# A change to a kernel

A Trainium2 kernel in Tile. Each change is traced through the code before it is run; then its result is given, and at the end why.

## The inputs

From the reference program:

~~~python
D_MODEL = 2048
BATCH = 1
SEQ = 256
DEPTH = 1
HEAD_DIM = 128
N_HEADS_SB = (D_MODEL // HEAD_DIM) // 2
N_HEADS_DSA = (D_MODEL // HEAD_DIM) - N_HEADS_SB
SB_WIDTH = N_HEADS_SB * HEAD_DIM
DSA_WIDTH = N_HEADS_DSA * HEAD_DIM
IDX_HEADS = 16
IDX_DIM = 64
TOPK_MAX = 256
ROPE_THETA = 500000.0
ROPE_FRACTION = 4
D_FF = 5504
CONV_WIDTH = 3
Q_BLOCK = 128
EPS = 1e-6
NEG_BIG = -1e30
COL_SIZES = (
    SB_WIDTH, SB_WIDTH, SB_WIDTH,
    DSA_WIDTH, HEAD_DIM, HEAD_DIM,
    IDX_HEADS * IDX_DIM, IDX_DIM,
    IDX_HEADS,
)
IN_COLS = sum(COL_SIZES)
SPLIT_POINTS = tuple(int(v) for v in np.cumsum(COL_SIZES)[:-1])
_first_inputs = first_inputs
_narrow_inputs = first_inputs
DEPTH_2 = 2
CHUNK = 64
A_HEADS = 6
A_DIM = A_HEADS * HEAD_DIM
B_HEADS = 6
B_Q_LORA = 512
B_KV_LORA = 256
B_NOPE = 128
B_ROPE = 64
B_V = 128
B_DIM = B_HEADS * B_V
ROPE_THETA_2 = 10000.0
C_HEADS = 4
C_QK = 64
C_V = 2 * C_QK
C_DIM = C_HEADS * C_V
REL_BUCKETS = 32
REL_MAX_DIST = 128
def setup_inputs(seed=0):
    out = dict(first_inputs(seed))
    for name, value in second_inputs(seed + 1).items():
        if name != "x":
            out[name + "_2"] = value
    return out
def setup_inputs(seed=0):
    import zlib
    import numpy as np
    out = dict(_drawn_inputs(seed))
    spreads = {}
    factors = {'norm_g_2': 8.0,
     'b_forget_2': 4.833,
     'mla_q_norm_g_2': 8.0,
     'w_uq_2': 4.701,
     'mla_kv_norm_g_2': 8.0,
     'w_ukv_2': 3.452,
     'lambda_q1_2': 8.0,
     'lambda_k1_2': 8.0,
     'lambda_q2_2': 64.0,
     'lambda_k2_2': 64.0,
     'diff_subln_g_2': 8.0,
     'rel_bias_2': 2.907,
     'final_norm_g_2': 8.795}
    for name, (base, spread) in spreads.items():
        noise = np.random.default_rng([zlib.crc32(name.encode()), seed]).standard_normal(out[name].shape)
        drawn = base * np.exp(spread * noise) if base else spread * noise
        out[name] = __import__('jax').numpy.asarray(drawn.astype(out[name].dtype))
    for name, factor in factors.items():
        out[name] = (out[name] * factor).astype(out[name].dtype)
    return out
~~~

## The kernel

This version passes the check below. Parts that the changes do not touch are left out, as marked.

~~~python
import math
from collections import deque
import numpy as np
import concourse.bass as bass
import concourse.tile as tile
from concourse import mybir
from concourse._compat import with_exitstack
F32 = mybir.dt.float32
F32R = mybir.dt.float32r
I32 = mybir.dt.int32
AF = mybir.ActivationFunctionType
ALU = mybir.AluOpType
AX = mybir.AxisListType
D = 2048
T = 256
P = 128
KD = D // P
# ... lines 18 to 29 left out
for _n in IN_SIZES:
    IN_OFF.append(IN_OFF[-1] + _n)
(O_AQ, O_AK, O_AV, O_AF, O_AG, O_CQ, O_CKV, O_KR, O_BG, O_DQ, O_DK, O_DV, O_DG, NIN2) = IN_OFF
COLUMNS = (
    ("c", 16), ("norm1_g", 16), ("b_ada", 96), ("sb_norm_g", 8), ("dsa_norm_g", 8), ("norm2_g", 16), ("final_norm_g", 16), ("norm_g_2", 32),
    ("mla_q_norm_g_2", 8), ("mla_kv_norm_g_2", 4), ("diff_subln_g_2", 2), ("final_norm_g_2", 16), ("conv_w0", 86), ("conv_w1", 86), ("conv_w2", 86), ("conv_b", 86),
)
TWO_PI = 2.0 * math.pi
# ... lines 38 to 54 stand in the diff
LEAD_IN, LEAD_FF = 4, 9
T5_AT = 180
def _t5_bucket(rel):
    n = np.abs(rel)
    base = np.where(rel > 0, 16, 0)
# ... lines 60 to 62 left out
def _constants():
    cols = []
    def put(name, a):
        full = np.zeros((P, a.shape[1]), np.float32)
# ... lines 67 to 86 left out
    def freq(width, rot, theta):
        half = rot // 2
        f = (np.float64(theta) ** (-np.arange(half) / half)).astype(np.float32)
        col, sign = np.zeros((P, 1), np.float32), np.zeros((P, 1), np.float32)
# ... lines 91 to 107 left out
class Lane:
    def __init__(self, psum, pool, n):
        self.psum, self.pool, self.n = psum, pool, n
    def ps(self, which, shape):
        return self.psum.tile(shape, F32, tag=f"l{self.n}{which}", name=f"l{self.n}{which}")
    def sb(self, tag, shape, dt=F32):
        return self.pool.tile(shape, dt, tag=f"l{self.n}_{tag}", name=f"l{self.n}_{tag}")
class Side:
    def __init__(self, lanes):
        self.lanes = lanes
        self.run = [None] * len(lanes)
        self.wait = deque()
        self.fresh = 0
        self.mid = [None] * len(lanes)
        self.tick = 0
        self.next = {}
        self.shut = ()
        self.open = {}
    def spawn(self, group, fn, after=()):
        self.open[group] = self.open.get(group, 0) + 1
        if group == "ada":
            self.wait.appendleft((group, fn, after))
        else:
            self.wait.append((group, fn, after))
    def pick(self, n):
        for j, (group, fn, after) in enumerate(self.wait):
            if self.tick >= self.next.get(group, 0) and not any(self.open.get(a, 0) for a in after):
                self.next[group] = self.tick + GAP.get(group, 0)
                del self.wait[j]
# ... lines 137 to 159 left out
        self.shut = lanes
        while any(self.run[n] is not None for n in lanes):
# ... lines 162 to 164 left out
    def late(self):
        for n in range(len(self.lanes)):
            while self.run[n] is not None and self.mid[n]:
                self.mid[n] = None
                self.resume(n)
    def drain(self, *groups):
        while any(self.open.get(g, 0) for g in groups):
            self.late()
            self.advance()
        self.late()
    def drain_all(self):
        while any(r is not None for r in self.run) or self.wait:
# ... lines 177 to 192 stand in the diff
        for kc, n in [(sum(k for k, _, _ in self.parts), T)] if whole else [(k, n) for k, n, _ in self.parts]:
            out.append((raw[:, at : at + kc * n].rearrange("p (k n) -> p k n", n=n), split[:, k0 : k0 + kc, :n]))
            at, k0 = at + kc * n, k0 + kc
        return out
@with_exitstack
def kernel_body(ctx, tc, I, out, plan):
    nc = tc.nc
    cst = I["constants"]
    PE, ACT, DVE = nc.tensor, nc.scalar, nc.vector
    cp = ctx.enter_context(tc.tile_pool(name="cp", bufs=1))
    sp = ctx.enter_context(tc.tile_pool(name="sp", bufs=1))
    wp = ctx.enter_context(tc.tile_pool(name="wp", bufs=1))
    lp = ctx.enter_context(tc.tile_pool(name="lp", bufs=1))
    dp = ctx.enter_context(tc.tile_pool(name="dp", bufs=1, space=bass.MemoryType.DRAM))
    pp = ctx.enter_context(tc.tile_pool(name="pp", bufs=1, space=bass.MemoryType.PSUM))
    ctx.enter_context(tc.manual_schedule())
    side = Side([Lane(pp, lp, n) for n in range(LANES)])
    XT = cp.tile([P, KD, T], F32, name="XT")
    def slot(tag, name):
        return sp.tile([P, 2, T], F32, tag=tag if isinstance(tag, str) else f"s{tag}", name=name)
    class Act:
        def __init__(self, letter, first=0, shift=0):
            self.letter, self.first, self.shift, self.t = letter, first, shift, {}
# ... lines 216 to 220 left out
        def H(self, k):
            return self.both(k)[:, 0, :]
        def L(self, k):
            return self.both(k)[:, 1, :]
    def b2(t, n=2):
        return t.unsqueeze(1).broadcast_to([t.shape[0], n, t.shape[1]])
    def ring(name, shape=(P, 2, T)):
        return lp.tile(list(shape), F32, tag="w", bufs=3, name=name)
    def const(name, tag=None, rows=P, eng=nc.gpsimd):
        o, n = CST[name]
# ... lines 231 to 239 stand in the diff
    kcol = cp.tile([P, 4], F32, name="kcol")
    DVE.memset(kcol[:, 0:1], 1.0)
    DVE.memset(kcol[:, 1:2], math.pi / 2)
    DVE.memset(kcol[:, 2:3], EPS)
    ONE, HALFPI, EPSC = kcol[:, 0:1], kcol[:, 1:2], kcol[:, 2:3]
    def split(dst, src, scale=None):
        h, l = dst
        ACT.activation(h, src, AF.Copy) if scale is None else ACT.activation(h, src, AF.Identity, scale=scale)
        if scale is None:
            DVE.tensor_tensor(l, src, h.bitcast(F32), ALU.subtract)
        else:
            DVE.scalar_tensor_tensor(l, src, scale, h.bitcast(F32), op0=ALU.mult, op1=ALU.subtract)
    def rsqrt(L, dst, ms, n, pre=None, w=T):
        er = L.sb("t1" if w == T else "rs1", [P, 2, w])
        e, r = er[:, 0], er[:, 1]
        if pre is not None:
            t = L.sb("t3", [P, w])
            DVE.tensor_tensor(t, ms, pre, ALU.mult)
            ms = t
        ACT.activation(r, ms, AF.Ln, scale=1.0 / n, bias=EPSC)
        DVE.tensor_scalar(e, ms, -0.5 / n, -0.5 * EPS, op0=ALU.mult, op1=ALU.add)
        ACT.activation(r, r, AF.Exp, scale=-0.5)
        DVE.tensor_tensor(e, e, r, ALU.mult)
        DVE.tensor_tensor(e, e, r, ALU.mult)
        DVE.scalar_tensor_tensor(dst, e, 1.5, r, op0=ALU.add, op1=ALU.mult)
    PC = cp.tile([P, sum(n for _, n in COLUMNS) - KD], F32, name="PC")
    nc.gpsimd.dma_start(PC, I["columns"][:, KD:])
    pcol = {name: sum(w for _, w in COLUMNS[1:j]) for j, (name, _) in enumerate(COLUMNS)}
    def col(name, j, n=1):
        o = pcol[name] + j
        return PC[:, o : o + n]
    for j in range(0, KD, 4):
        nc.sync.dma_start(XT[:, j : j + 4, :], I["x"][:, j : j + 4, :])
    posi = sp.tile([P, T], I32, tag="m3l", name="posi")
# ... lines 274 to 280 stand in the diff
        n = sum(kc * w for kc, w, _ in parts)
        w = I["weights"]
        nc.sync.dma_start(dst[:, :n], bass.AP(tensor=w.tensor, offset=w.offset + taken, ap=[[n, P], [1, n]]))
        plan.append((taken, n, parts))
        taken += P * n
    BLOCKS = [(f"k{k0}", k0 * P, D + k0 * P, (k1 - k0) * P) for k0, k1 in zip(ADA_PARTS, ADA_PARTS[1:])]
# ... lines 287 to 295 stand in the diff
        lo = o0 - o0 % w
        return t[:, lo : lo + 2 * w].rearrange("p (h c) -> p h c", h=2)[:, :, o0 - lo : o0 - lo + n]
    def ada_rows(acc, left, right, start=True, stop=True):
        w = right.shape[1] // 4
        for q in range(4):
            PE.matmul(acc[32 * q : 32 * q + 32, :], left.broadcast_to([P, 32]), right[:, q * w : (q + 1) * w], start=start, stop=stop,
                      tile_position=(0, 32 * q))
    def ada_finish(L, blk, acc):
        yield True
        nj = blk[3] // T
        sb = L.sb("t1", [P, nj * P])
        ACT.copy(sb, acc)
        yield
        yield
        ps = L.ps("b", [P, nj, P])
        for j in range(nj):
            PE.transpose(ps[:, j, :], sb[:, j * P : (j + 1) * P], ident)
        yield True
        dst, bias = (ada_view(t, blk[1] // P, blk[2] // P, 2 * nj).rearrange("p h (a j) -> p h a j", j=nj) for t in (MOD, col("b_ada", 0, 96)))
        src = ps.rearrange("p j (h a r) -> p h a j r", h=2, a=2)[:, :, :, :, 0]
        for h in range(2):
# ... lines 317 to 339 stand in the diff
        while ada_fifo and ada_fifo[0][3] + 1 <= ada["tick"]:
            (blk, engine), k, raw, _ = ada_fifo[0]
            if engine == "P":
                if ada["busy"] is None and k == 0:
# ... lines 344 to 373 stand in the diff
        ada["tick"] += 1
        ada_eat()
        side.advance()
        ada_fetch(n)
    def ada_until(*blocks):
        while any(b not in ada_done for b in blocks):
            due = any(p[0][0] in blocks for p in ada_plan)
            ada_tick(2 if due and ada["credit"] <= 0 else 0)
            side.late()
    def mod(part, m):
        return MOD[:, part * 16 + m : part * 16 + m + 1]
    steps = []
    def mm_feature(ps, act, ks, n, first, last):
# ... lines 387 to 397 left out
    def mm_halves(ps, act, ks, first, last):
        def go(wh, wl):
            order = [(j, m) for m in range(2) for j in range(len(ks))] if last else [(j, m) for j in range(len(ks)) for m in range(2)]
            for j, m in order:
                msl = slice(m * P, (m + 1) * P)
                end = last and j == len(ks) - 1
# ... lines 404 to 406 left out
    def mm_token(ps, act, ks, n, first, last):
# ... lines 408 to 416 left out
    def unit(loads, n, ks, act, evac, token=False, pre=None, kc=4, koff=0, pre_at=0, delay=0, halves=None):
        ps = [None]
        pieces = [ks[i : i + kc] for i in range(0, len(ks), kc)]
        for i, pk in enumerate(pieces):
            first, last = i == 0, i == len(pieces) - 1
            parts = [(len(pk), n, [(o, w, name, row + (pk[0] - koff) * P, c) for o, w, name, row, c in loads])]
            if halves:
                core = mm_halves(ps, act, pk, first, last)
            elif token:
                core = mm_token(ps, act, pk, n, first, last)
            else:
                core = mm_feature(ps, act, pk, n, first, last)
            def mm(wh, wl, first=first, core=core):
                if first and halves:
                    ps[0] = [pp.tile([P, 2, T], F32, tag=tag, bufs=2 if tag == "mm" else 1, name=tag) for tag in halves]
                elif first:
                    ps[0] = pp.tile([P, 2, T], F32, tag="mm", bufs=2, name="mm")
                core(wh, wl)
            steps.append(Step(parts, mm, (lambda: evac(ps[0])) if last else None, pre if i == pre_at else None, delay))
    def mat(name, c0, n, row=0):
        return [(0, n, name, row, c0)]
    G = {}
    HALF = (Act("m", 0, 4), Act("a", 0, 0))
    MIX, H2 = Act("m"), Act("a")
    free = deque()
    def mix_pair(i):
        for k in (2 * i, 2 * i + 1):
            if k not in MIX.t:
                MIX.t[k] = sp.tile([P, 2, T], F32R, tag=free.popleft(), name=f"mix{k}")
    RS1 = cp.tile([P, T], F32, tag="RSa", name="RS1")
# ... lines 447 to 460 stand in the diff
        PE.matmul(ps, ones, acc[:, 1, :], start=False, stop=True)
# ... lines 462 to 468 stand in the diff
        magic = 12582912.0
        DVE.tensor_scalar(g, f, 1.0 / TWO_PI, magic, op0=ALU.mult, op1=ALU.add)
        DVE.tensor_scalar(g, g, magic, None, op0=ALU.subtract)
        c1 = 6.28125
        c2 = float(np.float32(np.round((TWO_PI - c1) * 2**21) / 2**21))
# ... lines 474 to 479 stand in the diff
        ACT.activation(g, f, AF.Abs)
        for j in range(2):
            ACT.activation(COS1[:, j, :], g[:, j, :], AF.Sin, bias=HALFPI, scale=-1.0)
            ACT.activation(SIN1[:, j, :], f[:, j, :], AF.Sin)
        for j in range(2):
            DVE.tensor_scalar(SIN1[:, j, :], SIN1[:, j, :], freq[:, 2 + j : 3 + j], None, op0=ALU.mult)
        ACT.preload_act_table_set(LN_SET)
        yield
    def h_tile(act, k, RS, a, sh, pool=False):
        t = ring("ht", (P, T))
# ... lines 490 to 494 left out
        b = mod(sh, k)
        ACT.activation(act.H(k), t, AF.Identity, bias=b)
        DVE.scalar_tensor_tensor(act.L(k), t, b, act.H(k).bitcast(F32), op0=ALU.add, op1=ALU.subtract)
    def acol(dst, lo, n, part, gname):
        DVE.scalar_tensor_tensor(dst[:, lo : lo + n], MOD[:, part * 16 + lo : part * 16 + lo + n], 1.0, col(gname, lo, n), op0=ALU.add, op1=ALU.mult)
    perm1 = cp.tile([P, 2 * P], F32, tag="k3", name="perm1")
    causal = cp.tile([P, T], F32, name="causal")
    sbk = cp.tile([P, 512], F32, tag="k2", name="sbk")
    NTRI, STNEG, NONE_ = (sbk[:, j * P : (j + 1) * P] for j in range(3))
    DUPI, DUPX = (perm1[:, j * P : (j + 1) * P] for j in range(2))
    SDS = [(j + 16) % 32 for j in range(32)]
# ... lines 506 to 543 stand in the diff
        t = L.sb("t1", [P, 2, T])
        if isinstance(perm, list):
            DVE.stream_shuffle(t[:R, :nt], s[:R, :nt], perm)
            src = t[:R, :nt]
        else:
            ps = L.ps("a", [P, 2, T])
            PE.matmul(ps[:R, :nt, :], perm[:R, :R], s[:R, :nt, :], start=True, stop=True)
            src = ps[:R, :nt]
            yield True
        DVE.tensor_tensor(t[:R, :nt], src, b2(sin[:R], nt), ALU.mult)
        DVE.tensor_tensor(s[:R, :nt], s[:R, :nt], b2(cos[:R], nt), ALU.mult)
# ... lines 555 to 557 left out
        ps = L.ps("a", [P, 2, T])
# ... lines 559 to 573 left out
        ps = L.ps("b", [P, 2, 16])
# ... lines 575 to 580 left out
        ps = L.ps("b", [P, 2, P])
# ... lines 582 to 591 left out
            ps = [L.ps("ab"[j], [P, 2, T]) for j in range(2)]
# ... lines 593 to 621 left out
    def softmax(L, z, Pt, masks, scale, tag=""):
# ... lines 623 to 649 left out
    def merge(L, o, idx, g, acc, first):
        mix_pair(idx // 2)
        ACT.activation(MIX.H(idx), o, AF.Identity, scale=g)
        DVE.scalar_tensor_tensor(MIX.L(idx), o, g, MIX.H(idx).bitcast(F32), op0=ALU.mult, op1=ALU.subtract)
        sq = L.sb("t1", [P, 2, T])
# ... lines 655 to 665 left out
        ps = L.ps("b", [P, T])
        PE.matmul(ps, ones, acc, start=True, stop=True)
# ... lines 668 to 690 left out
    def sb_head(L, h):
# ... lines 692 to 703 left out
        ACT.activation(e, e, AF.Exp, scale=-1.0)
        ACT.activation(e, e, AF.Ln, bias=ONE)
        DVE.scalar_tensor_tensor(s, z, 0.0, e, op0=ALU.max, op1=ALU.add)
# ... lines 707 to 710 left out
        PE.matmul(z[:, T:384], NTRI, s[:, T:384], start=False, stop=True, skip_group_check=True)
# ... lines 712 to 716 left out
        PE.matmul(o, v[:, 0, hs], w[:, 0:T], start=True, stop=False, skip_group_check=True)
        PE.matmul(o[:, P:T], v[:, 1, hs], w[:, T:384], start=False, stop=True, skip_group_check=True)
        yield True
        merge(L, o, h, col("sb_norm_g", h), sqs, done["s"] == 0)
        done["s"] += 1
# ... lines 722 to 740 stand in the diff
    def rope_job(name, perm, R, cos, sin, group):
        return lambda: side.spawn(group, lambda L: rope_tile(L, S[name], perm, R, cos, sin))
    def h_part(L, lo, n):
        acol(a1, lo, n, 1, "norm1_g")
        yield
        for k in range(lo, lo + n):
            h_tile(HALF[k // 8], k, RS1, a1, 0)
            yield
    def after_qix():
        for qt in (1, 0):
            side.spawn("idx", lambda L, qt=qt: indexer(L, qt), after=("rix",))
# ... lines 752 to 764 left out
    class Whole:
        both = staticmethod(lambda k: HALF[k // 8].both(k))
        H = staticmethod(lambda k: HALF[k // 8].H(k))
        L = staticmethod(lambda k: HALF[k // 8].L(k))
    units = []
# ... lines 770 to 772 left out
    for j in range(4):
        then = rope_job(f"qix{j}", SIX, 96, COSI, SINI, "rix")
        u(f"qix{j}", 4352 + 256 * j, 256, f"m{j}h", then=both(then, after_qix) if j == 3 else then)
    u("kvds", 4096, 256, 0, then=kvds_job)
    for j in range(4):
        then = rope_job(f"qds{j}", SDS, 32, COSD, SIND, "rds")
        u(f"qds{j}", 3072 + 256 * j, 256, 1 + j, then=both(then, after_qds) if j == 3 else then)
    for j in range(4):
        u(f"ksb{j}", 1024 + 256 * j, 256, f"a{j}l")
        u(f"qsb{j}", 256 * j, 256, 5 + j, scale=P**-0.5)
        def heads(j=j):
            for h in (2 * j, 2 * j + 1):
                side.spawn("sb", lambda L, h=h: sb_head(L, h), after=("rix", "rds", "idx"))
# ... lines 786 to 809 stand in the diff
    def add_sq(acc, src, u, scale=None):
        sq = ring("sq")
        if scale is None:
            ACT.activation(sq, src, AF.Square)
        else:
            for j in range(2):
                ACT.activation(sq[:, j], src[:, j], AF.Square, scale=scale[j])
        if u == 0:
            nc.gpsimd.tensor_copy(acc, sq)
        else:
            nc.gpsimd.tensor_tensor(acc, acc, sq, ALU.add)
    def wout_evac(u, RS, last):
        def ev(ps):
            t = ring("wo")
            x = XT[:, 2 * u : 2 * u + 2, :]
            if last and u == 7:
                sq = G["lastsq"] = ring("sq")
            for j in range(2):
                DVE.scalar_tensor_tensor(t[:, j], ps[:, j, :], mod(2, 2 * u + j), RS, op0=ALU.mult, op1=ALU.mult)
                if last and u == 7:
                    DVE.tensor_tensor(x[:, j], x[:, j], t[:, j], ALU.add)
                    ACT.activation(sq[:, j], x[:, j], AF.Square)
            if not (last and u == 7):
                DVE.tensor_tensor(x, x, t, ALU.add)
                if last:
                    add_sq(sq1, x, u)
# ... lines 836 to 842 left out
        L = side.lanes[0]
        RS2 = G["RS2"] = cp.tile([P, T], F32, tag="RSa", name="RS2")
        ps = L.ps("b", [P, T])
# ... lines 846 to 853 left out
    def wout_start(groups, half):
        if half:
            ada_until("b4", "b5")
        side.drain(*groups)
# ... lines 858 to 864 left out
    for half, RS in ((1, RSd), (0, RSs)):
        ks = list(range(8 * half, 8 * half + 8))
        groups = ("dsa", "rsd") if half else ("sb", "rss")
        for u_ in range(8):
            unit(mat(W_OUT, 256 * u_, 256), 256, ks, MIX, wout_evac(u_, RS, half == 0),
                 pre=(lambda g=groups, h=half: wout_start(g, h)) if u_ == 0 else None)
# ... lines 871 to 875 left out
    def fold(dst, ps, more=False):
# ... lines 877 to 883 left out
    def part_evac(pair):
        def ev(ps):
            if pair in partial:
                fold(partial[pair], ps, more=True)
            else:
                partial[pair] = slot(f"m{pair // 2 + 1}{'hl'[pair % 2]}" if pair < 14 else 8 + len([x for x in FF_TWICE if 14 <= x < pair]), "part")
                fold(partial[pair], ps)
# ... lines 891 to 923 left out
        def ev(ps):
            if c == 0:
                down[u] = slot(u, "down")
                fold(down[u], ps)
                return
            fold(down[u], ps, more=True)
            if c == 2:
                for j in range(2):
                    m = 2 * u + j
                    DVE.scalar_tensor_tensor(XT[:, m, :], down[u][:, j, :], mod(5, m), XT[:, m, :], op0=ALU.mult, op1=ALU.add)
                ms = [2 * u, 2 * u + 1]
                for m in ms:
                    split((nxt.H(m), nxt.L(m)), XT[:, m, :], scale=fgn[:, m : m + 1])
                x = XT[:, 2 * u : 2 * u + 2, :]
                add_sq(sq1, x, u)
                add_sq(sq2, x, u, scale=[col("final_norm_g", m) for m in ms])
        return ev
    def up_unit(pair, k0, k1, evac, pre=None):
        unit([(0, P, W_UP, 0, pair * P), (P, P, W_UP, 0, D_FF + pair * P)], 256,
             list(range(k0, k1)), H2, evac, pre=pre, halves=BANKS[next(banks)])
    def ff_pass(k0, k1):
        if k0:
            hstart[len(steps) - LEAD_FF] = norm2_blocks(k0, k1), f"h2{k0}", lambda L: h2_rest(L, k0, k1)
        return (lambda: side.drain(f"h2{k0}")) if k0 else norm2
    for k0, k1 in zip(FF_PARTS, FF_PARTS[1:-1]):
        pre = ff_pass(k0, k1)
# ... lines 950 to 958 left out
        side.shut = ()
    XA = [Act("a"), Act("a")]
# ... lines 961 to 1017 left out
        t5 = cp.tile([P, 4, T], F32, tag="k4", name="t5")
# ... lines 1019 to 1025 left out
    def rs_cols(L, RS, dst, hold=0):
        for _ in range(hold):
            yield
        ps = L.ps("b", [P, 2, P])
# ... lines 1030 to 1036 left out
        ps = ms_ps(L, sq1)
# ... lines 1038 to 1046 left out
        rsqrt(L, r2, ps2, D, pre=q)
# ... lines 1048 to 1068 left out
        ps = ms_ps(L, sq1)
# ... lines 1070 to 1074 left out
    def layer(l):
# ... lines 1076 to 1080 left out
        last = l == 1
        kd = list(range(KD))
        def need_rs():
            side.drain("rsx")
        def fm_evac(name, i, RS, scale=None, then=None, nt=2, R=P, need=False):
            def ev(ps):
                if need:
                    need_rs()
                s = S2[name] = i() if callable(i) else slot(i, name)
                rs = RS() if callable(RS) else RS
                if scale is None:
                    DVE.tensor_tensor(s[:R, :nt], ps[:R, :nt], b2(rs[:R], nt), ALU.mult)
                else:
                    DVE.scalar_tensor_tensor(s[:R, :nt], ps[:R, :nt], scale, b2(rs[:R], nt), op0=ALU.mult, op1=ALU.mult)
                if then:
                    then(s)
            return ev
        def tm_evac(name, i, rcol, then=None):
            def ev(ps):
                side.drain("rsc")
                s = S2[name] = slot(i, name)
                for tt in range(2):
                    ACT.activation(s[:, tt], ps[:, tt, :], AF.Copy, scale=rcol[:, tt : tt + 1])
                if then:
                    then(s)
# ... lines 1106 to 1139 left out
        def fox(L, h):
# ... lines 1141 to 1147 left out
            M = L.sb("t2", [P, 384])
# ... lines 1149 to 1179 left out
                z = L.ps("ab"[j], [P, 384])
# ... lines 1181 to 1208 left out
        H, CQ, M = XA[l], Act("m", 0, 5), Act("m")
        R = {}
# ... lines 1211 to 1254 left out
        def lora_start():
            side.drain("x2")
# ... lines 1257 to 1259 left out
            R["acc", 2] = cp.tile([P, 2, T], F32, tag="sqq", name="sqq")
            R["acc", 1] = cp.tile([P, 2, T], F32, tag="sq2", name="sqk")
            R["x0"] = sp.tile([P, 4, T], F32, tag="x0", name="cq")
# ... lines 1263 to 1269 left out
        def gate(i):
# ... lines 1271 to 1282 left out
            def pre():
                if i == 1:
                    side.drain("lora")
                    R["x1"] = sp.tile([P, 4, T], F32, tag="x0", name="gates")
                if i == 4:
                    side.drain("mla", "diff")
                if i == 6:
                    side.drain("gate")
            unit(mat(W, off + 256 * j, 256), 256, kd, H, fm_evac(f"g{i}", WHERE[i], RSX, then=then), pre=pre)
        gate(0)
        def wait_lora():
            flush()
            side.drain("lora")
        def rs_of(nu):
            return lambda: R["rs", nu]
        for j in range(3):
            unit([(0, P, WUQ, 0, 384 * j), (P, P, WUQ, 0, 384 * j + 192)], 256, list(range(2, 6)), CQ,
                 fm_evac(f"qn{j}", 5 + j, rs_of(2)), pre=wait_lora if j == 0 else None, koff=2)
        def rope_b(name, nt=2):
# ... lines 1302 to 1305 left out
        for j in range(3):
            unit([(0, P, WUKV, 0, 512 * j), (P, P, WUKV, 0, 512 * j + 256)], 256, [0, 1], CQ, fm_evac(f"kn{j}", f"m{j}h", rs_of(1)),
                 pre=(lambda: side.drain("fox")) if j == 0 else None)
# ... lines 1309 to 1318 left out
        def wait_gates():
            flush()
            side.drain("gate")
        if not last:
            def wo_evac(u):
                def ev(ps):
                    x = XT[:, 2 * u : 2 * u + 2, :]
                    DVE.tensor_tensor(x, x, ps, ALU.add)
                    for m in (2 * u, 2 * u + 1):
                        split((XA[1].H(m), XA[1].L(m)), XT[:, m, :], scale=col("norm_g_2", 16 + m))
                    add_sq(sq1, x, u)
                return ev
            for u_ in range(8):
                unit(mat(WO, 256 * u_, 256), 256, kd, M, wo_evac(u_), pre=wait_gates if u_ == 0 else None)
        else:
            fin = {}
            def fin_evac(u):
                def ev(ps):
                    x = XT[:, 2 * u : 2 * u + 2, :]
                    if u < 7:
                        DVE.tensor_tensor(x, x, ps, ALU.add)
                        add_sq(sq1, x, u)
                    else:
                        sq = fin["sq"] = ring("sq")
                        for j in range(2):
                            DVE.tensor_tensor(x[:, j], x[:, j], ps[:, j, :], ALU.add)
                            ACT.activation(sq[:, j], x[:, j], AF.Square)
                    for j in range(2):
                        ACT.activation(x[:, j], x[:, j], AF.Copy, scale=col("final_norm_g_2", 2 * u + j))
                return ev
            pres = {0: wait_gates, 7: lambda: ACT.preload_act_table_set(LN_SET)}
# ... lines 1350 to 1369 left out
    at = 0
    for lo, hi, count in ADA_STEPS:
# ... lines 1372 to 1374 left out
    for lo, hi, count in ADA_FFN_STEPS:
        spread(n_wout + lo, n_wout + hi, count)
    steps[n_wout + T5_AT].pre = lambda: side.spawn("t5", t5_job)
    late = late_consts()
    starts = {2 + 2 * n: (lambda: next(late, None)) for n in range(4)}
    deferred = []
    soon = []
    def flush():
        while soon or deferred:
            todo = soon[:] + [f for _, f in deferred]
            soon.clear()
            deferred.clear()
            for f in todo:
# ... lines 1388 to 1393 stand in the diff
            w = wp.tile([P, 4 * T], F32, tag="raw", bufs=RAW, name="raw")
            fetch(w, st.parts)
            bufs[j] = w
    def high(j):
        if 0 <= j < N:
            st = steps[j]
            w = bufs[j]
            wh = wp.tile([P, 4, T], F32R, tag="wh", bufs=HIGH_AHEAD + 1, name="wh")
            for a, h in st.views(w, wh):
                ACT.activation(h, a, AF.Copy)
            bufs[j] = (w, wh)
    def low(j):
        if 0 <= j < N:
            st = steps[j]
            w, wh = bufs[j]
            wl = wp.tile([P, 4, T], F32R, tag="wl", bufs=3, name="wl")
# ... lines 1410 to 1427 stand in the diff
            starts[i]()
        if i in hstart:
            blocks, group, job = hstart[i]
            ada_until(*blocks)
# ... lines 1432 to 1437 stand in the diff
        low(i + 2)
        todo = soon[:] + [f for due, f in deferred if due <= i]
        soon.clear()
        deferred[:] = [(due, f) for due, f in deferred if due > i]
# ... lines 1442 to 1447 stand in the diff
    flush()
# ... lines 1449 to 1455 stand in the diff
    vec = {n: np.asarray(inputs[n]) for n, _ in COLUMNS if not n.startswith("conv_w")}
    vec.update({f"conv_w{w}": np.asarray(inputs["conv_w"])[0, w] for w in range(3)})
    a["columns"] = np.ascontiguousarray(np.concatenate([vec[n].reshape(-1, P) for n, _ in COLUMNS]).T)
    a["constants"] = _constants()
    a["weights"] = np.empty(sum(np.asarray(inputs[n]).size for n in WEIGHTS), np.float32)
    return a
def lay_weights(dst, inputs, plan):
    full = {n: np.asarray(inputs[n]) for n in WEIGHTS}
    end = 0
    for at, n, parts in plan:
        assert at == end
        end = at + P * n
        block, o = dst[at:end].reshape(P, n), 0
        for kc, width, pieces in parts:
# ... lines 1470 to 1481 stand in the diff
        aps[name] = nc.dram_tensor(f"in_{name}_dram", a.shape, mybir.dt.from_np(a.dtype), kind="ExternalInput").ap()
    out = nc.dram_tensor("out_0_dram", (P, KD, T), F32, kind="ExternalOutput").ap()
    plan = []
    with tile.TileContext(nc) as tc:
# ... lines 1486 to 1488 left out
    return np.ascontiguousarray(r.results[0]["out_0_dram"].transpose(2, 1, 0)).reshape(1, T, D)
~~~

## The check

Each version is built for the chip and then run in the instruction-level simulator with its race detector on. The run must end, and the outputs must be finite and agree with the reference within bounds. A version can fail by a data race, a semaphore race, a deadlock, NaN or inf, wrong values, a read of memory that it has not written, or a refusal by the build. The simulator fills memory that was never written with NaN and refuses most reads of bytes that still belong to an earlier tile. Tile gives a tile its slot at its first write; tiles of one tag take their slots in the order in which the code first writes them, while other ready work may be reordered; a deadlock over slots is found when the kernel is built. The race detector takes semaphore waits and drains, with what follows from them, as order. Queue order serves between TensorE's matmuls and transposes, except in the row-tile case below; on another engine it does not order a compute instruction's write after an earlier compute instruction's read, whatever the distance. It also counts as data races, when nothing orders them, two engines on one PSUM bank and 32-partition quadrant, reads included; two matmuls from different row tiles of one tiling mode into one bank and quadrant; and two Pool instructions in which different Q7 cores both read or both write the same 16 partitions, the cores being counted from each operand's start partition. A wait on an engine's compute instruction covers its earlier compute instructions. Most reads of SBUF or PSUM bytes last written under another tensor's name are refused, padding included.

## Change 1, to the kernel above

~~~diff
--- before.py
+++ after.py
@@ -38,17 +38,17 @@
 LN_SET = "natural_log_exp_and_others"
 CST = {}
 LANES = 3
-RAW, AHEAD, HIGH_AHEAD = 6, 4, 3
-ROPE_AT, SETUP_FROM = 7, 2
+RAW, AHEAD, HIGH_AHEAD = 7, 4, 3
 GAP = {"diff": 2, "sb": 1}
 ADA_FIFO = 3
-ADA_FIRST = (1, 6)
-ADA_PARTS = (0, 2, 4, 8, 12, 16)
-ADA_ENGINES = "PPPPPPPPDDDDD"
-ADA_STEPS = ((0, 5, 7), (5, 17, 16), (17, 29, 16), (29, 40, 16), (41, 88, 60))
+ADA_PARTS = (0, 1, 2, 4, 6, 8, 12, 16)
+ADA_ENGINES = "TTTTTTTPPPTTTTT"
+ADA_STEPS = ((0, 5, 8), (5, 11, 8), (11, 20, 8), (20, 30, 16), (30, 44, 16), (44, 92, 60))
 ADA_EXTRA = 11
 ADA_FFN_STEPS = ((2, 26, 21), (80, 230, 32))
-IN_PASSES = ((0, 22, 0, 2), (0, 22, 2, 4), (0, 17, 4, 8), (0, 5, 8, 12), (0, 5, 12, 16), (5, 17, 8, 16), (17, 22, 4, 16))
+IN_PASSES = ((0, 8, 0, 1, ""), (0, 8, 1, 2, ""), (8, 22, 0, 2, ""), (0, 22, 2, 4, "add"), (0, 8, 4, 6, "put"), (0, 8, 6, 8, "put"), (8, 17, 4, 8, "put"), (17, 22, 4, 8, "put"),
+             (0, 5, 8, 12, "put"), (5, 10, 8, 12, "put"), (0, 5, 12, 16, "put"), (5, 10, 12, 16, "put"), (10, 17, 8, 16, "put"), (17, 22, 8, 16, "put"))
+IN_WIDE = 8
 FF_TWICE = (0, 1, 3, 4, 7, 9, 10, 12, 13, 16, 18, 22, 24)
 FF_PARTS = (0, 8, 16)
 H2_TILES = (0, 4, 5, 8)
@@ -177,16 +177,22 @@
             self.advance()
             self.late()
 class Step:
-    __slots__ = ("parts", "mm", "post", "pre", "delay", "ada")
-    def __init__(self, parts, mm, post=None, pre=None, delay=0):
-        self.parts, self.mm, self.post, self.pre, self.delay, self.ada = parts, mm, post, pre, delay, 0
-    def join(self, other, kc):
+    __slots__ = ("parts", "mm", "post", "pre", "delay", "ada", "prep")
+    def __init__(self, parts, mm, post=None, pre=None, delay=0, prep=None):
+        self.parts, self.mm, self.post, self.pre, self.delay, self.ada, self.prep = parts, mm, post, pre, delay, 0, prep
+    @staticmethod
+    def join(steps, kc):
         def mm(wh, wl):
-            for st, ks in ((self, slice(0, kc)), (other, slice(kc, 2 * kc))):
-                st.mm(wh[:, ks], wl[:, ks])
-            self.post()
-            other.post()
-        return Step(self.parts + other.parts, mm, pre=self.pre)
+            for x, st in enumerate(steps):
+                st.mm(wh[:, x * kc : (x + 1) * kc], wl[:, x * kc : (x + 1) * kc])
+            for st in steps:
+                if st.post:
+                    st.post()
+        def prep():
+            for st in steps:
+                if st.prep:
+                    st.prep()
+        return Step([p for st in steps for p in st.parts], mm, pre=steps[0].pre, prep=prep)
     def views(self, raw, split):
         at, k0, out = 0, 0, []
         whole = all(n == T for _, n, _ in self.parts)
@@ -231,9 +237,12 @@
         t = cp.tile([P, n], F32, tag=tag or f"c_{name}", name=f"c_{name}")
         eng.dma_start(t[:rows], cst[:rows, o : o + n])
         return t
-    ident = const("ident", eng=nc.sync)
+    crow = [sp.tile([P, 1024], F32, tag="x0", name="crow"), cp.tile([P, 1024], F32, tag="k4", name="crow")]
+    for h in range(2):
+        ACT.dma_start(crow[h][:1], I["c"][:, 1024 * h : 1024 * (h + 1)])
     ccol = cp.tile([P, KD], F32, name="ccol")
-    nc.sync.dma_start(ccol, I["columns"][:, :KD])
+    ACT.dma_start(ccol, I["columns"][:, :KD])
+    ident = const("ident")
     freq = const("freq")
     ones = cp.tile([P, P], F32, name="ones")
     DVE.memset(ones, 1.0)
@@ -274,7 +283,14 @@
     nc.gpsimd.dma_start(posi, bass.AP(tensor=I["positions"].tensor, offset=I["positions"].offset, ap=[[0, P], [1, T]]))
     MOD = cp.tile([P, 96], F32, name="MOD")
     csil = cp.tile([P, KD], F32, name="csil")
-    ACT.activation(csil, ccol, AF.Silu)
+    CROW = cp.tile([P, D], F32, name="CROW")
+    SUMS = cp.tile([P, 2, 8, 2], F32, name="SUMS")
+    def c_rows():
+        for j in range(4):
+            ps = side.lanes[j % 2].ps("ab"[j // 2], [P, 512])
+            PE.matmul(ps, ones[:1], crow[j // 2][:1, 512 * (j % 2) : 512 * (j % 2 + 1)], start=True, stop=True)
+            ACT.activation(CROW[:, 512 * j : 512 * (j + 1)], ps, AF.Silu)
+        ACT.activation(csil, ccol, AF.Silu)
     taken = 0
     def fetch(dst, parts):
         nonlocal taken
@@ -287,9 +303,12 @@
     BLOCKS += [(f"b{b}", 1024 * b, 1024 * b + 512, 512) for b in (4, 5)]
     BLOCKS += [(f"n{k0}", 3 * D + k0 * P, 4 * D + k0 * P, 512) for k0 in range(0, KD, 4)]
     BLOCKS += [(f"b{b}", 1024 * b, 1024 * b + 512, 512) for b in (10, 11)]
-    ada_plan = deque((b, e, k) for b, e in zip(BLOCKS, ADA_ENGINES) for k in range(0, KD, 512 // b[3]))
+    def ada_columns(b):
+        return [(h, j) for j in range(b[3] // P) for h in range(2)]
+    ada_plan = deque((b, e, x) for b, e in zip(BLOCKS, ADA_ENGINES)
+                     for x in ([(h, j, g) for h, j in ada_columns(b) for g in range(2)] if e == "T" else range(0, KD, 512 // b[3])))
     ada_fifo = deque()
-    ada = {"tick": 0, "credit": 0, "n": 0, "pend": 0, "busy": None, "limit": RAW}
+    ada = {"tick": 0, "credit": 0, "busy": None, "limit": 8}
     ada_done = set()
     def ada_view(t, o0, o1, n):
         w = o1 - o0
@@ -317,23 +336,16 @@
             DVE.tensor_tensor(dst[:, h], src[:, h], bias[:, h], ALU.add)
         yield
         ada_done.add(blk[0])
-    def ada_cols(L, blk, rows):
-        yield
-        yield
-        acc = L.ps("a", [P, blk[3] // 2])
-        ada_rows(acc, ones[:, :1], rows)
-        yield from ada_finish(L, blk, acc)
-        ada["pend"] -= 1
     def ada_on_pe(L, blk):
         w = blk[3]
         acc = L.ps("a", [P, w // 2])
-        for k0 in range(0, KD, 512 // w):
-            while not (ada_fifo and ada_fifo[0][3] + 1 <= ada["tick"]):
+        for k0 in range(0, KD, 1024 // w):
+            while not (len(ada_fifo) > 1 and ada_fifo[1][3] + 1 <= ada["tick"]):
                 yield
-            raw = ada_fifo.popleft()[2]
-            for x in range(512 // w):
-                k = k0 + x
-                ada_rows(acc, csil[:, k : k + 1], raw[:, 2 * w * x : 2 * w * (x + 1)], k == 0, k == KD - 1)
+            for k in range(k0, k0 + 1024 // w, 512 // w):
+                raw = ada_fifo.popleft()[2]
+                for x in range(512 // w):
+                    ada_rows(acc, csil[:, k + x : k + x + 1], raw[:, 2 * w * x : 2 * w * (x + 1)], k + x == 0, k + x == KD - 1)
         ada["busy"] = None
         yield from ada_finish(L, blk, acc)
     def ada_eat():
@@ -344,30 +356,26 @@
                     ada["busy"] = blk
                     side.spawn("ada", lambda L: ada_on_pe(L, blk))
                 return
-            w = blk[3]
-            if k == 0:
-                if ada["pend"] == 2:
-                    return
-                ada["n"] += 1
-                ada["pend"] += 1
-                even = ada["n"] % 2
-                ada["acc"] = (sp if even else cp).tile([P, 1024], F32, tag="x0" if even else "k4", name="acc")[:, : 2 * w]
-            for x in range(512 // w):
-                src, c = raw[:, 2 * w * x : 2 * w * (x + 1)], csil[:, k + x : k + x + 1]
-                if k + x == 0:
-                    DVE.tensor_scalar(ada["acc"], src, c, None, op0=ALU.mult)
-                else:
-                    DVE.scalar_tensor_tensor(ada["acc"], src, c, ada["acc"], op0=ALU.mult, op1=ALU.add)
             ada_fifo.popleft()
-            if k + 512 // w == KD:
-                side.spawn("ada", lambda L, blk=blk, acc=ada["acc"]: ada_cols(L, blk, acc))
+            h, j, g = k
+            DVE.tensor_tensor_reduce(raw, raw, CROW[:, 1024 * g : 1024 * (g + 1)], 1.0, 0.0, ALU.mult, ALU.add, SUMS[:, h, j, g : g + 1])
+            nj = blk[3] // P
+            if k == (1, nj - 1, 1):
+                dst, bias = (ada_view(t, blk[1] // P, blk[2] // P, nj) for t in (MOD, col("b_ada", 0, 96)))
+                DVE.tensor_tensor(dst, SUMS[:, :, :nj, 0], bias, ALU.add)
+                DVE.tensor_tensor(dst, dst, SUMS[:, :, :nj, 1], ALU.add)
+                ada_done.add(blk[0])
     def ada_fetch(n, hold=0):
         ada["credit"] += n
         while ada["credit"] > 0 and ada_plan and len(ada_fifo) < ada["limit"]:
             blk, engine, k = ada_plan.popleft()
             raw = wp.tile([P, 1024], F32, tag="raw", bufs=RAW, name="ada")
             w = blk[3]
-            fetch(raw, [(512 // w, 2 * w, [(0, w, ("w_ada", 0), k * P, blk[1]), (w, w, ("w_ada", 0), k * P, blk[2])])])
+            if engine == "T":
+                h, j, g = k
+                fetch(raw, [(1, 1024, [(0, 1024, ("w_ada.T", 0), 1024 * g, blk[1 + h] + P * j)])])
+            else:
+                fetch(raw, [(512 // w, 2 * w, [(0, w, ("w_ada", 0), k * P, blk[1]), (w, w, ("w_ada", 0), k * P, blk[2])])])
             ada_fifo.append(((blk, engine), k, raw, ada["tick"] + hold))
             ada["credit"] -= 1
     def ada_tick(n):
@@ -447,14 +455,17 @@
     a1 = cp.tile([P, KD], F32, name="a1")
     acc = cp.tile([P, 2, T], F32, tag="sq1", name="sqacc")
     def start_x():
+        ps = side.lanes[-1].ps("b", [P, T])
         for j in range(8):
+            x = XT[:, 2 * j : 2 * j + 2, :]
             sq = ring("sq")
-            ACT.activation(sq, XT[:, 2 * j : 2 * j + 2, :], AF.Square)
-            if j == 0:
-                DVE.tensor_copy(acc, sq)
+            if j % 2:
+                DVE.tensor_tensor(sq, x, x, ALU.mult)
             else:
-                DVE.tensor_tensor(acc, acc, sq, ALU.add)
-            yield
+                ACT.activation(sq, x, AF.Square)
+            for m in range(2):
+                PE.matmul(ps, ones, sq[:, m], start=j == 0 and m == 0, stop=j == 7 and m == 1)
+        return ps
     def ms_ps(L, acc, which="b"):
         ps = L.ps(which, [P, T])
         PE.matmul(ps, ones, acc[:, 0, :], start=True, stop=False)
@@ -462,7 +473,7 @@
         return ps
     COS1, SIN1 = slot("m1l", "cos1"), slot("m2l", "sin1")
     def rope_tables():
-        f, g, pf = slot("m1h", "rpa"), slot("m2h", "rpb"), slot("m3h", "posf")
+        f, g, pf = slot("a5h", "rpa"), slot("a5l", "rpb"), slot("a6h", "posf")
         DVE.tensor_copy(pf[:, 0, :], posi)
         for j in range(2):
             DVE.tensor_scalar(f[:, j, :], pf[:, 0, :], freq[:, j : j + 1], None, op0=ALU.mult)
@@ -474,6 +485,7 @@
         c3 = float(np.float32(TWO_PI - c1 - c2))
         for c in (c1, c2, c3):
             DVE.scalar_tensor_tensor(f, g, -c, f, op0=ALU.mult, op1=ALU.add)
+        yield
         lim = float(np.nextafter(np.float32(math.pi), np.float32(0)))
         DVE.tensor_scalar(f, f, lim, -lim, op0=ALU.min, op1=ALU.max)
         yield
@@ -506,38 +518,23 @@
     SIX = [(j + 8) % 16 if j < 16 else j for j in range(32)]
     COSD, COSI, SIND, SINI = COS1[:, 0, :], COS1[:, 1, :], SIN1[:, 0, :], SIN1[:, 1, :]
     xn = slot("a4h", "xn")
-    def setup():
-        rope = rope_tables()
-        for n, _ in enumerate(start_x()):
-            if n == ROPE_AT:
-                next(rope)
-            yield
-        next(rope)
-        rsqrt(side.lanes[-1], RS1, ms_ps(side.lanes[-1], acc), D)
-        DVE.tensor_tensor(xn, XT[:, :2, :], b2(RS1), ALU.mult)
-        yield
     def late_consts():
         DVE.memset(NONE_, -1.0)
         for t, nm in ((perm1, "perm1"), (causal, "causal"), (NTRI, "ntri"), (STNEG, "stneg")):
             o, n = CST[nm]
             ACT.dma_start(t, cst[:, o : o + n])
             yield
-    def first_tiles():
-        for k in range(2):
-            x = xn[:, k, :]
-            v = ring("hv", (P, T))
-            a, b = a1[:, k : k + 1], mod(0, k)
-            ACT.activation(HALF[0].H(k), x, AF.Identity, bias=b, scale=a)
-            DVE.tensor_scalar(v, x, a, b, op0=ALU.mult, op1=ALU.add)
-            DVE.tensor_tensor(HALF[0].L(k), v, HALF[0].H(k).bitcast(F32), ALU.subtract)
-    prep = setup()
-    for _ in range(8):
-        next(prep)
-    for n in range(8):
-        ada_tick(1)
-        side.late()
-        if n >= SETUP_FROM:
-            next(prep, None)
+    def first_tile(k):
+        x = xn[:, k, :]
+        v = ring("hv", (P, T))
+        a, b = a1[:, k : k + 1], mod(0, k)
+        ACT.activation(HALF[0].H(k), x, AF.Identity, bias=b, scale=a)
+        DVE.tensor_scalar(v, x, a, b, op0=ALU.mult, op1=ALU.add)
+        DVE.tensor_tensor(HALF[0].L(k), v, HALF[0].H(k).bitcast(F32), ALU.subtract)
+    def second_tile():
+        ada_until("k1")
+        acol(a1, 1, 1, 1, "norm1_g")
+        first_tile(1)
     S = {}
     W_IN = ("w_in", 0)
     def rope_tile(L, s, perm, R, cos, sin, nt=2):
@@ -722,19 +719,18 @@
         done[8 + h] = 1
         if done.get(8 + (h ^ 1)):
             free.extend([f"s{5 + h // 2}", f"a{h // 2}l", f"a{h // 2}h"])
-    def in_evac(name, i, first, last, scale=None, then=None):
+    def in_evac(name, i, first, last, how, scale=None, then=None):
         R = 80 if name == "small" else P
         nt = 1 if name == "small" else 2
         def ev(ps):
             if first:
                 S[name] = slot(i, name)
-                ACT.activation(S[name][:R, :nt], ps[:R, :nt], AF.Copy, scale=1.0 if scale is None else scale)
+            s = S[name][:R, :nt]
+            f = scale if last and scale is not None else 1.0
+            if how == "add":
+                DVE.tensor_tensor(s, ps[:R, :nt], s, ALU.add)
             else:
-                s = S[name][:R, :nt]
-                if scale is None:
-                    DVE.tensor_tensor(s, ps[:R, :nt], s, ALU.add)
-                else:
-                    DVE.scalar_tensor_tensor(s, ps[:R, :nt], scale, s, op0=ALU.mult, op1=ALU.add)
+                ACT.activation(s, ps[:R, :nt], AF.Copy, scale=f)
             if last and then:
                 then()
         return ev
@@ -786,24 +782,71 @@
             if j == 3:
                 side.spawn("rss", lambda L: rs_o(L, sqs, RSs), after=("sb",))
         u(f"vsb{j}", 2048 + 256 * j, 256, f"a{j}h", then=heads, token=True)
-    def in_unit(ks, first, last, name, c0, n, i, scale=None, then=None, token=False, pre=None):
-        unit(mat(W_IN, c0, n), n, ks, Whole, in_evac(name, i, first, last, scale, then), token=token, pre=pre)
     hstart = {}
-    def in_pass(lo, hi, k0, k1, part=None):
-        if part:
-            hstart[len(steps) - LEAD_IN] = (part,), "h" + part, lambda L: h_part(L, k0, k1 - k0)
+    BANK_ALL = [("mm", 2), ("mm", 2)] + [(f"l{n}{x}", 1) for n in range(LANES) for x in "ab"]
+    open_at = []
+    def in_unit(n, k0, k1, how, bank, held, kc=4):
+        (name, c0, w, i), kw = units[n][0], dict(units[n][1])
+        first, last = k0 == 0, k1 == KD
+        nt = (w + P - 1) // P
+        R = min(w, P)
+        token = kw.pop("token", False)
+        end = n not in held if k0 == 0 else True
+        ps = held.get(n) or [None]
+        ev = in_evac(name, i, first or n in held, last, how, **kw)
+        out = []
+        def prep():
+            ps[0] = pp.tile([P, 2, T], F32, tag=bank[0], bufs=bank[1], name=bank[0])
+            if how == "put":
+                ACT.copy(ps[0][:R], S[name][:R] if nt == 2 else b2(S[name][:R, 0, :]))
+        for k in range(k0, k1, kc):
+            ks = list(range(k, min(k + kc, k1)))
+            start, stop = k == k0 and (k0 == 0 or how == "add"), k + kc >= k1 and end
+            core = (mm_token if token else mm_feature)(ps, Whole, ks, w, start, stop)
+            extra = None
+            if w < P and stop:
+                def extra(wh, k=ks[0]):
+                    PE.matmul(ps[0][:R, 1, :], wh[:, 0, :R], Whole.H(k), start=False, stop=True, skip_group_check=True)
+            def mm(wh, wl, core=core, extra=extra):
+                core(wh, wl)
+                if extra:
+                    extra(wh)
+            st = Step([(len(ks), w, [(0, w, W_IN, ks[0] * P, c0)])], mm, (lambda: ev(ps[0])) if stop else None,
+                      prep=prep if k == k0 and bank else None)
+            out.append(st)
+        return out
+    held, turn, at = {}, 0, 0
+    for lo, hi, k0, k1, how in IN_PASSES:
+        fresh = k0 == at and k0 > 1
+        at = max(at, k1)
+        if fresh:
+            hstart[len(steps) - LEAD_IN] = (f"k{k0}",), f"hk{k0}", lambda L, k0=k0, n=k1 - k0: h_part(L, k0, n)
+        here, kw = [], k1 - k0
         for n in range(lo, hi):
-            args, kw = units[n]
-            in_unit(list(range(k0, k1)), k0 == 0, k1 == KD, *args, **kw, pre=(lambda: side.drain("h" + part)) if part and n == lo else None)
-        if k1 - k0 == 2:
-            tail = steps[-(hi - lo) :]
-            del steps[-(hi - lo) :]
-            steps.extend(a.join(b, 2) for a, b in zip(tail[::2], tail[1::2]))
-    at = 0
-    for lo, hi, k0, k1 in IN_PASSES:
-        fresh = k0 == at and k0 > 0
-        at = max(at, k1)
-        in_pass(lo, hi, k0, k1, f"k{k0}" if fresh else None)
+            if k1 <= 2 and n < 8:
+                if k0 == 0:
+                    held[n] = [None]
+                bank = BANK_ALL[n] if k0 == 0 else None
+            elif kw <= 4 and lo >= 0 and k1 < 12:
+                bank = (BANK_ALL[:2] + BANK_ALL[4:6])[turn % 4]
+                turn += 1
+            else:
+                bank = BANK_ALL[0]
+            here.append(in_unit(n, k0, k1, how, bank, held, kc=min(4, kw)))
+        if k0 == 1:
+            held.clear()
+        if kw < 4:
+            g = 4 // kw
+            here = [Step.join([x[0] for x in here[j : j + g]], kw) for j in range(0, len(here), g)]
+        else:
+            here = [st for x in here for st in x]
+        if fresh:
+            here[0].pre = lambda k0=k0: side.drain(f"hk{k0}")
+        if k0 == 1:
+            here[0].pre = second_tile
+        if k1 == 12 and lo == 5:
+            open_at.append(len(steps) + len(here) + 2)
+        steps.extend(here)
     n_in = len(steps)
     sq1 = acc
     a2 = cp.tile([P, KD], F32, name="a2")
@@ -1388,6 +1431,9 @@
                 f()
     bufs = {}
     N = len(steps)
+    def prep(j):
+        if j < N and steps[j].prep:
+            steps[j].prep()
     def load(j):
         if 0 <= j < N:
             st = steps[j]
@@ -1410,18 +1456,32 @@
             for (a, h), (_, l) in zip(st.views(w, wh), st.views(w, wl)):
                 DVE.tensor_tensor(l, a, h.bitcast(F32), ALU.subtract)
             bufs[j] = (wh, wl)
-    for j in range(AHEAD):
-        load(j)
+    side.shut = (1,)
+    ada_fetch(4)
+    load(0)
+    load(1)
+    ada_fetch(4)
+    load(2)
+    load(3)
     ada["limit"] = ADA_FIFO
-    ada_fetch(*ADA_FIRST)
-    high(0)
+    c_rows()
+    ms = start_x()
+    ACT.preload_act_table_set(LN_SET)
+    rsqrt(side.lanes[-1], RS1, ms, D)
+    ada_until("k0")
+    acol(a1, 0, 1, 1, "norm1_g")
+    for m in range(2):
+        DVE.tensor_tensor(xn[:, m], XT[:, m, :], RS1, ALU.mult)
+        if m == 0:
+            first_tile(0)
+            high(0)
     low(0)
-    ada_until("k0")
-    acol(a1, 0, 2, 1, "norm1_g")
-    first_tiles()
+    prep(0)
     for j in range(1, HIGH_AHEAD):
         high(j)
     low(1)
+    rope = rope_tables()
+    ropes = {4: rope, 5: rope, 6: rope}
     for i in range(N):
         st = steps[i]
         if i in starts:
@@ -1432,6 +1492,10 @@
             side.spawn(group, job)
         if st.pre:
             st.pre()
+        if i in open_at:
+            side.shut = ()
+        if i in ropes:
+            next(ropes[i])
         ada_tick(st.ada)
         load(i + AHEAD)
         high(i + HIGH_AHEAD)
@@ -1442,6 +1506,7 @@
         for f in todo:
             f()
         side.late()
+        prep(i + 1)
         st.mm(*bufs.pop(i))
         if st.post:
             deferred.append((i + 1 + st.delay, st.post))
@@ -1449,7 +1514,7 @@
     side.drain_all()
     finish()
 WEIGHTS = ("w_ada", "w_in", "w_out", "w_up", "w_down", "w_in_2", "w_uq_2", "w_ukv_2", "w_out_2")
-AS_THEY_ARE = ("positions", "b_forget_2", "lambda_q1_2", "lambda_k1_2", "lambda_q2_2", "lambda_k2_2", "rel_bias_2")
+AS_THEY_ARE = ("c", "positions", "b_forget_2", "lambda_q1_2", "lambda_k1_2", "lambda_q2_2", "lambda_k2_2", "rel_bias_2")
 def layout(inputs):
     a = {n: np.ascontiguousarray(inputs[n]) for n in AS_THEY_ARE}
     a["x"] = np.ascontiguousarray(np.asarray(inputs["x"])[0].reshape(T, KD, P).transpose(2, 1, 0))
@@ -1470,12 +1535,15 @@
             b = block[:, o : o + kc * width].reshape(P, kc, width)
             o += kc * width
             for c, w, (name, l), row, c0 in pieces:
+                if name.endswith(".T"):
+                    b[:, 0, c : c + w] = full[name[:-2]][l, row : row + w, c0 : c0 + P].T
+                    continue
                 b[:, :, c : c + w] = full[name][l, row : row + kc * P, c0 : c0 + w].reshape(kc, P, w).transpose(1, 0, 2)
     assert end == dst.size
 def kernel(**inputs):
     import concourse.bacc as _bacc
     from concourse.bass_utils import run_bass_kernel_spmd as _run
-    nc = _bacc.Bacc("TRN2", target_bir_lowering=False, num_devices=1)
+    nc = _bacc.Bacc("TRN2", target_bir_lowering=False, num_devices=1, dynamic_dma_scratch_size=4096)
     arrays, aps = {}, {}
     for name, a in layout(inputs).items():
         arrays[f"in_{name}_dram"] = a
~~~

### Trace

1. The diff, hunk by hunk.
- Constants: `RAW` 6 to 7, new `ADA_PARTS`, `ADA_ENGINES` with "T", fourteen `IN_PASSES`.
- `Step`: a `prep` slot; `join` takes a list.
- `crow` (tags `x0`, `k4`), `ccol` load on ACT, `ident` on gpsimd.
- `CROW` [P,2048], `SUMS` [P,2,8,2], `c_rows` on banks l0a, l1a, l0b, l1b.
- `ada_plan` with (h,j,g) items; `ada_cols` removed; `ada_on_pe` pops two tiles; `tensor_tensor_reduce` in place on `raw`.
- `start_x`: 16 matmuls into l2b. Rope tags a5h, a5l, a6h, one more `yield`. `first_tile`, `second_tile`.
- `in_evac` gains `how`; `in_unit` seeds PSUM through `ACT.copy`; `BANK_ALL`, `held`, `open_at`.
- Prologue reordered, `prep(i + 1)`, `side.shut = (1,)`.
- Input "c", ".T" layout, `dynamic_dma_scratch_size=4096`.

2. Is `c_rows` written before it is read? `crow[h][:1]` is loaded, and only `[:1]` is read. Each `ps` is [P,512] fp32, one bank, with `start=True`. The four Silu calls cover `CROW` 0:2048, and `c_rows()` precedes the first `ada_eat`. Closed.

3. Raw slots in the prologue. Block k0 has w=128, so 2 columns × 2 = 4 items; k1 has 4. The order is `ada_fetch(4)`, load 0, load 1, `ada_fetch(4)`: slots 1–4 take k0, 5–6 the loads, 7 the first k1 item. The other three k1 items, load 2 and load 3 wait for freed slots. `ada_until("k0")` runs `ada_tick(0)`: tick becomes 1, and `0 + 1 <= 1` holds for all eight items, so all eight reduces are traced, in fifo order on DVE. Four k0 reduces free four slots (three k1 items, load 2); the first k1 reduce frees one for load 3. These reduces depend on `CROW` and follow `rsqrt`, which depends on `XT`, loaded earlier on the sync queue. No cycle forms.

4. `SUMS` indices. For nj up to 4, items cover (h, j<nj, g), and the last is (1, nj−1, 1), matching `k == (1, nj - 1, 1)`. The reads `SUMS[:, :, :nj, 0/1]` touch written elements only. The ".T" block is w_ada[1024g : 1024g+1024, c0 : c0+128].T, partition = output column, times `CROW` half g: the sum is right. "TTTTTTTPPPTTTTT" has 15 letters, against 7+2+4+2 = 15 blocks. Whether the builder accepts `tensor_tensor_reduce` with these operands, the Trainium skill does not say.

5. `ada_on_pe`. P blocks b4, b5, n0 have w=512: 8 trips of 2 tiles give k=0…15, `start` at k=0, stop at k=15. `limit` 3 admits two tiles in the fifo. Closed.

6. The seed. `prep` does `ACT.copy(ps[0][:R], S[name]...)` when `how == "put"`, and `start = k == k0 and (k0 == 0 or how == "add")` is False for every "put" pass. The matmuls must therefore add onto ScalarE data. The Trainium skill, PSUM — Partial Sum Buffer, states that ScalarE writes leave the written-bits alone, and that a matmul without the first flag adds where the bit is set and overwrites where it is clear. The question: are all 512 columns of the bank set, on every quadrant used, at each "put"?

7. Banks per pass. After the first two passes, whose units are held one per bank, passes with `kw <= 4 and k1 < 12` rotate over mm, mm, l1a, l1b; passes ending at 12 or 16 use mm only. Before the first "put" (0,8,4,6) these banks saw passes 1–4.
- Full-width feature or token groups write both halves `[:, 0]`, `[:, 1]` on 128 partitions. The passing code depends on both halves accumulating over k, so after such a group all bits are likely set, though this rests on where the omitted `mm_feature`/`mm_token` lines place the first flag: a second clear while the first half still accumulates would have broken its sum already. Those lines are left out.
- The narrow unit "small" (R=80, nt=1) is the exception. In pass 1 it has `start=True`, which clears three quadrants and sets half 0 only. `extra` at `stop` writes `ps[0][:R, 1, :]` with `start=False`, setting half 1 on those quadrants. Quadrant 3 is not cleared by an 80-row write; it keeps the bits of `c_rows` (lane banks) or of later full-width groups.

8. "small" in the add pass. With `start=True` on a rotating bank, quadrants 0–2 are cleared, half 0 is set, `extra` sets half 1. Quadrant 3 keeps what the bank's earlier full-width group set: turn 0–13 of pass 3 puts full-width units on all four banks if "small" is among n<8. The 22 units are 4 qix + kvds + 4 qds + 12 sb = 21, plus one defined in the omitted lines 770–772, ahead of qix0, so "small" is unit 0. It sits in mm slot 0 in passes 1–2. Bits are full after `extra`.

9. "small" in put passes. `b2(S[name][:R, 0, :])` seeds both halves, so the never-written `S[:, 1]` is not read, and `extra` adds onto finite data that `ev` ignores (`[:R, :nt]`). The suspicion of NaN closes on that line.

10. Can a lane job clear l1a/l1b between puts? `side.shut = (1,)` holds until `open_at`, after pass (5,10,8,12), when only mm is used. `wout`, later groups use `start` as before. Lanes 0 and 2 hold units 2,3,6,7 only for steps 0–3; their `prep` allocates after `c_rows` and `rsqrt` have released the tags, and the ada blocks in that window are "T", with no PSUM. That `shut` bars new jobs on lane 1 rests on omitted lines.

11. Order of seed and previous evacuation. Pass 5: units 0–7, `kw=2`, four joined steps with posts run inside `mm`. Pass 6 step 0 is prepped before pass 5's last `mm`, reading S of units 0,1, evacuated three steps earlier. Its banks are the pair other than the one in flight (turn parity: 14+22 = 36, pairs alternate). For 5-unit passes, (0,5,12,16) reads results at least five steps old; deferred posts run at i+1, before `prep(i + 2)`.

12. mm slots with bufs=2. In iteration i, `todo` evacuates step i−1's unit, then `prep(i + 1)` takes that slot while unit i holds the other. On ACT the evacuation precedes the seed. With the rotation mm, mm, l1a, l1b no more are live. The first later `unit` allocates at its own `mm`, after the post. No cycle.

13. Scale. `f = scale if last` applies P**-0.5 once to the full sum; the single "add" pass is not last. K coverage: units 0–7: 0-1-2-4-6-8; 8–21: 0-2-4-8; then 0–9: 8-12-16; 10–21: 8-16. Fresh jobs start at k0 = 2, 4, 6, 8, 12; tiles 0 and 1 come from `first_tile`. Pass 4 starts at step 2+2+7 = 11, so hstart index 7 is valid. In pass 2 `first or n in held` is evaluated before `held.clear()`.

14. Rope. Three `yield`s match `next` at i=4,5,6. Tags a5h, a5l, a6h are released before vsb/HALF[1] tiles need a-tags at k=8.

15. Space: `CROW` +8192 B, one raw slot +4096 B, `SUMS` 128 B, total 12416 B; the scratch shrinks from 16384 to 4096, +12288 B. Net growth is 128 B; the total cannot be formed.

16. Weighing. No printed line gives a certain fault. The riskiest access is the `start=False` matmul onto the ScalarE seed, closed by `extra` and `side.shut = (1,)`. Remaining risks, in the order met: a build refusal over space or `tensor_tensor_reduce`, a slot deadlock on raw, wrong sums from cleared bits. The forecast is a pass.

Verdict before the run: it passes the check (chance of passing: 57 in 100).

### Result

The version passed the check. It also gave the right result on a Trainium2 chip.

## Why change 1 passed

A near version read memory that it had not written, or went out of bounds:

~~~text
RuntimeError: Attempt to read data for psum tensor mm_1123 (id: 50) accessed memory that's potentially conflicting with
  - mm_1039 (line 799, id: 46)
~~~

From that version to this one:

~~~diff
--- before.py
+++ after.py
@@ -799,5 +799,5 @@
             ps[0] = pp.tile([P, 2, T], F32, tag=bank[0], bufs=bank[1], name=bank[0])
             if how == "put":
-                ACT.copy(ps[0][:R, :nt], S[name][:R, :nt])
+                ACT.copy(ps[0][:R], S[name][:R] if nt == 2 else b2(S[name][:R, 0, :]))
         for k in range(k0, k1, kc):
             ks = list(range(k, min(k + kc, k1)))
~~~

The weak place is the narrow unit (`R = 80`, `nt = 1`) in the "put" passes. There `start` is False, so the matmuls add onto the ScalarE seed. The Trainium skill, PSUM — Partial Sum Buffer, states that ScalarE writes leave the written-bits alone and that a matmul without the first flag adds where the bit is set. `extra` writes `ps[0][:R, 1, :]` with `start=False`; the previous group in that bank left those bits set, so `extra` adds and thereby reads half 1.

The deciding rule is the check's, and the message shows it at work: most reads of bytes that still belong to an earlier tile are refused. The near version seeded only `ps[0][:R, :nt]`, so half 1 of `mm_1123` still belonged to `mm_1039`, an earlier tile of the same tag. The message names no instruction; the reader is likely `extra`, the only printed access to half 1 for that unit. `b2(S[name][:R, 0, :])` writes both halves under the new tile and avoids the unwritten half of `S`.

`extra` stands in the passing kernel too. In its "add" pass `start=True` clears the bits, so it overwrites; in "put" passes the wider seed protects it. `ev` reads only `[:R, :nt]`, so the stale sum likely would not reach the output on a chip (not run).

The trace in hindsight. The forecast was right. Step 9 found the deciding line, but framed the risk as NaN, not a refused read; step 16 credited `extra` and `side.shut = (1,)` and omitted the seed's width.

Step 7 reads as if `extra` ran in pass 1: `end` is False for held units there, so `extra` first runs in pass 2. Step 8's claim that "small" is unit 0 rests on left-out lines, as do parts of steps 7 and 10. Step 14 is wrong on `vsb`: its tiles, tags `a0h` to `a3h`, are first written by the evacuations of pass 3, not at k=8; these are not the rope tags, so its conclusion does not change. Step 15's total was not formed.

The result settles the build doubts (space, `tensor_tensor_reduce`), the raw-slot deadlock and the sums.

To carry over. When a PSUM tile is seeded by a ScalarE copy and then accumulated with `start=False`, check that the seed covers every region any such matmul touches, filler matmuls on an unused half of a narrow unit included.
